# A change to a kernel

A Trainium2 kernel in raw Bass. Each change is traced through the code before it is run; then its result is given, and at the end why.

## The inputs

From the reference program:

~~~python
D_MODEL = 1024
BATCH = 1
SEQ = 512
DEPTH = 1
CHUNK = 64
POOL_GROUPS = 4
POOL_WINDOWS = (2, 4, 8, 16)
POOL_WIDTH = D_MODEL // 2
POOL_GROUP_DIM = POOL_WIDTH // POOL_GROUPS
SB_HEAD_DIM = 64
SB_HEADS = D_MODEL // 128
SB_WIDTH = SB_HEADS * SB_HEAD_DIM
SB_BLOCK = 128
MEM_LEN = 256
X_HEADS = 4
X_HEAD_DIM = D_MODEL // 16
X_WIDTH = X_HEADS * X_HEAD_DIM
N_BRANCHES = 3
D_FF = -(-8 * D_MODEL // (3 * 256)) * 256
RMS_EPS = 1e-6
IN_WIDTH = POOL_WIDTH + 3 * SB_WIDTH + X_WIDTH + N_BRANCHES * D_MODEL
DEPTH_2 = 2
N_MIXERS = 2
N_HGRN_LAYERS = (DEPTH_2 + 1) // 2
N_MLA_LAYERS = DEPTH_2 // 2
HGRN_EXPAND = 128
HGRN_HEADS = D_MODEL // HGRN_EXPAND
HGRN_VDIM = D_MODEL // HGRN_HEADS
HGRN_CHUNK = 64
MLA_HEADS = D_MODEL // 128
MLA_NOPE = 128
MLA_ROPE = 64
MLA_QK_HEAD = MLA_NOPE + MLA_ROPE
MLA_V_HEAD = 128
MLA_Q_LORA = D_MODEL // 4
MLA_KV_LORA = D_MODEL // 4
ROPE_THETA = 10000.0
Q_BLOCK = 128
D_FF_2 = 2816
FFN_CONV = 3
_drawn_inputs = setup_inputs
def setup_inputs(seed=0):
    out = dict(first_inputs(seed))
    for name, value in second_inputs(seed + 1).items():
        if name != "x":
            out[name + "_2"] = value
    return out
def setup_inputs(seed=0):
    import zlib
    import numpy as np
    out = dict(_drawn_inputs(seed))
    spreads = {}
    factors = {'pool_scale': 3.601,
     'norm_mem': 8.0,
     'norm_mix_post': 3.002,
     'norm_ffn_pre': 2.834,
     'norm_ffn_post': 4.221,
     'norm_mix_2': 5.392,
     'norm_ffn_2': 4.335,
     'hgrn_out_norm_2': 7.423,
     'mla_q_a_norm_2': 8.0,
     'mla_kv_a_norm_2': 8.0,
     'mla_q_norm_2': 8.0,
     'mla_k_norm_2': 8.0,
     'ffn_conv_b_2': 8.0}
    for name, (base, spread) in spreads.items():
        noise = np.random.default_rng([zlib.crc32(name.encode()), seed]).standard_normal(out[name].shape)
        drawn = base * np.exp(spread * noise) if base else spread * noise
        out[name] = __import__('jax').numpy.asarray(drawn.astype(out[name].dtype))
    for name, factor in factors.items():
        out[name] = (out[name] * factor).astype(out[name].dtype)
    return out
~~~

## The kernel

This version passes the check below. Parts that the changes do not touch are left out, as marked.

~~~python
from contextlib import ExitStack
import numpy as np
import concourse.bass as bass
from concourse import mybir
P = 128
S = 512
D = 1024
KD = D // P
M = 256
FF = 2816
NFF = FF // P
GROUPS = (12, NFF - 12)
EPS = 1e-6
NEG = -1.0e30
TB = S // P
TILE = S
# ... lines 17 to 24 left out
LEVELS = (64, 32, 16, 8, 4, 2, 1)
ZOFF = (0, 512, 1024, 896)
ZW = 1280
# ... lines 28 to 52 left out
    def mark(self, *event):
        self.n += 1
        assert self.table.setdefault(event, self.n) == self.n, event
        return self.sem, 1
    def at(self, *event):
        return self.sem, self.table[event] if self.counted else 0
class NoInstruction:
    def then_inc(self, sem, by):
        return self
# ... lines 62 to 71 left out
    def wait_ge(self, sem, value):
        if self.real and self.met.get(id(sem), 0) < value:
            self.met[id(sem)] = value
            self.op.wait_ge(sem, value)
# ... lines 76 to 79 left out
class Memory:
# ... lines 81 to 95 left out
        self.rstd = sb("rstd", TILE)
# ... lines 97 to 100 left out
        self.T = Signal(sem("s_tensor_done"))
        self.A = Signal(sem("s_scalar_done"))
        self.V = Signal(sem("s_vector_done"))
# ... lines 104 to 106 left out
        self.s_lo = sem("s_weights_low")
# ... lines 108 to 117 left out
    def col(self, name, k=0, n=1):
        c = COL[name] + k
        return self.par[:, c:c + n]
    def gb(self, b, w=512, off=0):
        return self.g_bank[:, b * 512 + off:b * 512 + off + w]
    def ab(self, b, w=512, off=0):
        return self.a_bank[:, b * 512 + off:b * 512 + off + w]
    def bank(self, b, w=512):
# ... lines 126 to 152 left out
def unit_of(m, *event):
    return m.U.table[event] - 1
def high_to(m, s, u):
    while s.unit <= min(u, m.n_units - 1):
        high(m, s)
# ... lines 158 to 167 left out
        ins = t.op.matmul(out, m.wh[:, c:c + P], xl, start=False, stop=stop and n == len(pairs) - 1,
                          skip_group_check=True)
# ... lines 170 to 175 left out
        ins = products(m, t, out, base, pairs, start=q == 0, stop=q == 3)
# ... lines 177 to 189 left out
def pe_wide(m, t, kb, events, xh, xl, bank=None, half=()):
    bank = bank or m.gb
# ... lines 192 to 194 left out
        ins = products(m, t, tokens(bank(b), half), base, [(kb, tokens(xh[:, sl], half), tokens(xl[:, sl], half))],
                       start=kb == 0 and half != (1,), stop=kb == KD - 1)
# ... lines 197 to 203 left out
    s.op.activation(out, ps, ACT.Ln, bias=m.col("eps"), scale=1.0 / size).then_inc(*m.A.mark(*event, "ln"))
    s.wait_ge(*m.A.at(*event, "ln"))
    s.op.activation(out, out, ACT.Exp, scale=-0.5).then_inc(*m.A.mark(*event))
def pe_split_sum(m, t, event, out, ones, parts):
    for n, x in enumerate(parts):
        ins = t.op.matmul(out, ones, x, start=n == 0, stop=n == 1, skip_group_check=True)
    ins.then_inc(*m.T.mark(*event))
def act_operand(m, s, stage, j, src, hi, gain, width=TILE):
    s.op.activation(hi, src, ACT.Identity, scale=gain).then_inc(*m.A.mark(stage, "high", j))
    act_square(m, s, stage, j, src, width)
def act_square(m, s, stage, j, src, width=TILE):
# ... lines 215 to 224 left out
def dve_operand(m, v, stage, j, src, hi, lo, gain, width=TILE):
# ... lines 226 to 240 left out
def pe_norm_start(m, t, stage, events):
    if stage == "hgrn":
        t.wait_ge(*m.A.at("ffn0out", "rstd", 1))
    for kb, half in pieces(stage):
# ... lines 245 to 247 left out
        pe_wide(m, t, kb, events, m.nh, m.nl, half=half)
# ... lines 249 to 267 left out
def act_norm_start(m, s, stage, first):
    first = unit_of(m, *first)
    high_to(m, s, first + WIDE + (3 if stage == "ffn0" else 1))
    s.tables(LOGEXP)
    s.wait_ge(*m.T.at(stage, "total"))
    act_rstd(m, s, (stage, "rstd"), m.rstd[:, :], m.ab(3), D)
    if not stage.startswith("ffn"):
        high_to(m, s, first + 2 * WIDE - (stage == "hgrn"))
        s.ahead = True
def dve_scaled(m, v, dst, ps, scale=1.0):
    if scale == 1.0:
# ... lines 279 to 284 stand in the diff
    ins.then_inc(*m.T.mark(*event))
MEMORY_PARTS = ((0, 2), (2, 4), (4, 8))
def memory_part(j):
    return [a <= j < b for a, b in MEMORY_PARTS].index(True)
def memory_tiles(m, j):
    mem = m.big[:, 4 * TILE:8 * TILE]
# ... lines 291 to 296 stand in the diff
        for kb in range(KD):
            if j == 0:
                t.wait_ge(*m.V.at("first", "low"))
                if kb == KD // 2:
                    take_unit(m, t)
            _, hi, lo = memory_tiles(m, kb)
            t.wait_ge(*m.V.at("mem", "low", kb))
            ins = products(m, t, m.ab(j // 2, M, (j % 2) * M), base, [(kb, hi, lo)], start=kb == 0 and j % 2 == 0,
# ... lines 305 to 319 left out
def act_start(m, s):
    def highs(stage, tiles):
        for j in tiles:
            (src, hi, _), gain = start_tile(m, stage, j)
            s.wait_ge(*((m.s_x[j // 2], 16) if stage == "in" else (m.s_mem[memory_part(j)], 16)))
            s.op.activation(hi, src, ACT.Identity, scale=gain).then_inc(*m.A.mark(stage, "high", j))
# ... lines 326 to 333 left out
    for half in range(2):
        sl = slice(half * UNIT // 2, (half + 1) * UNIT // 2)
        ins = s.op.activation(m.wh[:, sl], m.raw[:, sl], ACT.Copy)
        if half == 0:
            ins.then_inc(*m.A.mark("first", "high"))
# ... lines 339 to 352 left out
def dve_start(m, v):
# ... lines 354 to 357 left out
    def weights(units):
        for u in units:
            sl = slice(u % SLOTS * UNIT, (u % SLOTS + 1) * UNIT)
            v.wait_ge(m.s_hi, u + 1)
            v.op.tensor_tensor(m.wl[:, sl], m.raw[:, sl], m.wh[:, sl].bitcast(F32), ALU.subtract).then_inc(m.s_lo, 1)
    def sums(stage, out):
        for j in range(1, KD):
            v.wait_ge(*m.A.at(stage, "square", j))
            if j > 1:
# ... lines 367 to 372 stand in the diff
    lows("mem", range(1))
    sl = slice(UNIT // 2, UNIT)
    v.wait_ge(m.s_hi, 1)
    v.op.tensor_tensor(m.wl[:, sl], m.raw[:, sl], m.wh[:, sl].bitcast(F32), ALU.subtract).then_inc(m.s_lo, 1)
# ... lines 377 to 384 left out
def dve_memory_values(m, v):
    v.wait_ge(*m.A.at("mem", "rstd"))
# ... lines 387 to 393 left out
def act_memory_values(m, s):
    s.wait_ge(*m.T.at("mem", "values"))
    s.op.activation(m.big[:, 4 * M:6 * M], m.ab(2), ACT.Copy).then_inc(*m.A.mark("mem", "values"))
# ... lines 397 to 400 left out
    src, dst = p, a
    for _ in range(g + 1):
        src, dst = dst, (b if dst is a else a)
    return p, a, b, src, dst
def pe_pool(m, t, g):
    bank = pool_bank(g)
    *_, src, _ = pool_tiles(m, g)
    t.wait_ge(*m.V.at("pool", "mixed", g))
    t.op.matmul(m.gb(bank), m.col("w_mix", g * P, P), src, start=True, stop=True).then_inc(*m.T.mark("pool", g))
# ... lines 410 to 413 left out
    s.op.activation(dst, m.gb(pool_bank(g)), ACT.Identity, scale=m.col("pool_scale", g))\
# ... lines 415 to 433 left out
    src, dst = p, a
# ... lines 435 to 441 left out
        src, dst = dst, (b if dst is a else a)
# ... lines 443 to 450 left out
def pe_cross(m, t):
    keys, vals, xq, prob, pt = cross_tiles(m)
    def tile(tb, half):
        bank = pool_bank(tb + 1)
# ... lines 455 to 460 left out
    def scores(tb):
# ... lines 462 to 472 left out
    for tb in range(TB):
# ... lines 474 to 515 left out
def act_cross(m, s):
    _, _, _, prob, pt = cross_tiles(m)
# ... lines 518 to 525 left out
    for tb in range(TB):
# ... lines 527 to 529 left out
        for h in range(4):
            ins = s.op.activation(prob[:, h * M:(h + 1) * M], m.a_bank[:, h * M:(h + 1) * M], ACT.Exp,
                                  bias=nb[:, h:h + 1], scale=0.125, accum_out=sm[:, h:h + 1])
# ... lines 533 to 572 left out
    for tb in range(TB):
# ... lines 574 to 609 left out
        ins = s.op.activation(stick_stacks(m, hh)[1][rows[0 if own else 1], :], q[rows[0], :], ACT.Copy)
# ... lines 611 to 616 left out
        ins = s.op.activation(stick_stacks(m, hh)[0][own, :], k[own, :], ACT.Copy)
# ... lines 618 to 633 left out
        ins = v.op.tensor_tensor(keys[other, :], k[own, :], keys[own, :].bitcast(F32), ALU.subtract)
# ... lines 635 to 656 left out
        ins = t.op.matmul(zb[:, ZOFF[kb]:ZOFF[kb] + P], ident, mask, start=False, stop=False, skip_group_check=True)
# ... lines 658 to 682 left out
    for half in range(2):
# ... lines 684 to 730 left out
    s.op.activation(x, x, ACT.Exp, scale=-1.0).then_inc(*m.A.mark("stick", "exp", i, hh))
    s.wait_ge(*m.A.at("stick", "exp", i, hh))
    s.op.activation(x, x, ACT.Ln, bias=m.col("one")).then_inc(*m.A.mark("stick", "ln", i, hh))
# ... lines 734 to 744 left out
def act_stick(m, s, i):
    vtok = stick_tiles(m)[3]
    keep = [m.rstd2, m.ss[:, :]]
    first = unit_of(m, "stick", "v", i) - 2
# ... lines 749 to 887 left out
def pe_project_mix(m, t):
    hi, lo = m.bigr[:, 0:8 * TILE], m.bigr[:, 8 * TILE:16 * TILE]
# ... lines 890 to 896 left out
    for half in range(2):
# ... lines 898 to 912 left out
def pe_half_total(m, t, stage, half):
    t.wait_ge(*m.V.at(stage, "sum", KD - 1, half))
    pe_sum_over_partitions(m, t, (stage, "total", half), half_total(m, stage, half), tokens(m.ss[:, :], (half,)))
# ... lines 916 to 928 left out
def act_project_mix(m, s):
    first = unit_of(m, "mixed", 0)
# ... lines 931 to 953 left out
    return m.bank(j) if stage == "hgrn" and j >= WIDE else m.big_tile(j)
def act_post_norm(m, s, before, stage, gain):
    late = fourth_unit(m, stage)
    for n, (j, half) in enumerate(pieces(stage)):
        src, hi, _ = residual_tile(m, j)
        s.wait_ge(*m.V.at(stage, "residual", j, *half))
        s.op.activation(tokens(hi, half), tokens(src, half), ACT.Identity, scale=m.col(gain, j))\
# ... lines 961 to 983 left out
def dve_last_branch(m, v, post_gain):
    j, h, f = KD - 1, residual_tile(m, KD - 1)[0], m.big_tile(KD - 1)
    for half in ((0,), (1,)):
        v.op.scalar_tensor_tensor(out=tokens(f, half), in0=last_mixed(m, *half), scalar=m.col(post_gain, j),
                                  in1=tokens(m.rstd2, half), op0=ALU.mult, op1=ALU.mult)\
            .then_inc(*m.V.mark("ffn0", "branch", j, *half))
    v.wait_ge(*m.V.at("ffn0", "branch", j, 1))
    v.op.tensor_tensor(h, h, f, ALU.add).then_inc(*m.V.mark("ffn0", "residual", j))
def dve_post_norm(m, v, before, stage, post_gain, gain):
    todo = pieces(stage)
    def low(j, half):
        if stage == "hgrn" and j >= GPSIMD_LOWS:
            return
        src, hi, lo = (tokens(x, half) for x in residual_tile(m, j))
        v.wait_ge(*m.A.at(*piece_event(stage, "high", j, half)))
        v.op.scalar_tensor_tensor(out=lo, in0=src, scalar=m.col(gain, j), in1=hi.bitcast(F32), op0=ALU.mult,
                                  op1=ALU.subtract).then_inc(*m.V.mark(*piece_event(stage, "low", j, half)))
    if stage == "ffn0":
        low(*todo[0])
    for n, (j, half) in enumerate(todo):
# ... lines 1004 to 1012 left out
    if stage == "ffn0":
        dve_unit_low(m, v, fourth_unit(m, stage))
    if stage == "hgrn":
        for j in range(1, VECTOR_SUMS + 1):
# ... lines 1017 to 1019 left out
            v.op.tensor_tensor(m.ss[:, :], m.ss[:, :], square_place(m, j), ALU.add).then_inc(*m.V.mark(stage, "sum", j))
    else:
        for j in range(1, KD):
            dve_square_sum(m, v, stage, j)
# ... lines 1024 to 1030 stand in the diff
    v.wait_ge(m.s_lo, u)
    v.op.tensor_tensor(m.wl[:, sl], m.raw[:, sl], m.wh[:, sl].bitcast(F32), ALU.subtract).then_inc(m.s_lo, 1)
def ffn_first(n, g, idx, half):
# ... lines 1034 to 1044 left out
def pe_down_bank_free(m, t, n, g, b):
# ... lines 1046 to 1050 left out
    elif g:
        t.wait_ge(*m.A.at(stage, "kept", 0, b))
    else:
        t.wait_ge(*m.A.at(stage, "rstd"))
# ... lines 1055 to 1113 left out
def act_ffn(m, s, n):
# ... lines 1115 to 1119 left out
    for g, count in enumerate(GROUPS):
        s.tables(SILU)
        for idx in range(count):
            for half in range(2):
                y, c = ffn_y(m, n, idx, half), 22 * half + tile0 + idx
                s.wait_ge(*m.V.at(stage, "scaled", g, idx, half))
                if n:
# ... lines 1127 to 1130 left out
                    s.op.activation(y, m.sq_tile(half), ACT.Identity, bias=m.col(f"conv_b{n - 1}", c),
                                    scale=m.col(f"conv_w{n - 1}", 88 + c)).then_inc(*m.A.mark(stage, "tap2", g, idx, half))
# ... lines 1133 to 1148 left out
        for j in range(KD):
            if n == 0 and g == 0:
                s.wait_ge(*ffn_out(m, stage, g, j))
                s.op.activation(m.big_tile(j), m.bank(j), ACT.Copy).then_inc(*m.A.mark(stage, "kept", g, j))
# ... lines 1153 to 1161 left out
            elif n == 1 and g:
                h, hi, _ = residual_tile(m, j)
# ... lines 1164 to 1167 left out
        for half in range(2):
            act_half_rstd(m, s, "ffn0out", half)
def dve_ffn(m, v, n):
# ... lines 1171 to 1175 left out
    for g, count in enumerate(GROUPS):
        for idx in range(count):
# ... lines 1178 to 1180 left out
            for half in range(2):
# ... lines 1182 to 1185 left out
                if n:
# ... lines 1187 to 1191 left out
                    v.op.scalar_tensor_tensor(out=y[:, 2:S], in0=u[:, 0:S - 2], scalar=w(0), in1=y[:, 2:S], op0=ALU.mult,
                                              op1=ALU.add).then_inc(*m.V.mark(stage, "tap0", g, idx, half))
# ... lines 1194 to 1196 left out
            hi, lo = ffn_operand(m, idx)
            v.wait_ge(*m.A.at(stage, "high", g, idx))
            v.op.tensor_tensor(lo, x, hi.bitcast(F32), ALU.subtract).then_inc(*m.V.mark(stage, "low", g, idx))
        if n == 1 and g == 0:
            dve_rope(m, v)
        for j in range(KD):
            f, (h, _, _) = m.big_tile(j), residual_tile(m, j)
            if n == 0 and g:
                out = branch_tile(m, "hgrn", j)
                v.wait_ge(*ffn_out(m, stage, g, j))
                v.wait_ge(*m.A.at(stage, "kept", 0, KD - 1))
                if j < KD - 1:
                    v.op.tensor_tensor(out, f, m.bank(j), ALU.add).then_inc(*m.V.mark(stage, "kept", g, j))
# ... lines 1210 to 1215 left out
            elif n:
# ... lines 1217 to 1219 left out
                v.op.tensor_tensor(h, h, m.bank(j), ALU.add).then_inc(*m.V.mark(stage, "residual", g, j))
        tile0 += count
def dve_last_kept(m, v):
    f, ps = m.big_tile(KD - 1), m.bank(KD - 1)
    for half in range(2):
        out = tokens(ps, (half,))
        v.op.tensor_tensor(out, tokens(f, (half,)), out, ALU.add).then_inc(*m.V.mark("ffn0", "kept", 1, KD - 1, half))
        if half == 0:
            dve_square_sum(m, v, "ffn0out", KD - 2)
            dve_half_sum(m, v, "ffn0out", 0)
# ... lines 1230 to 1237 stand in the diff
    v.op.tensor_tensor(h, h, ps, ALU.add).then_inc(*m.V.mark(stage, "residual", j))
    for k in ((j - 1,) if j < KD - 1 else (j - 1, j)):
        if k >= 0:
            src, hi, lo = residual_tile(m, k)
            dve_operand(m, v, stage, k, src, hi, lo, m.col(gain, k))
def pe_fourth_tile(m, t, stage, tile, quarters):
# ... lines 1244 to 1246 left out
    ins = products(m, t, m.gb(3), base, pairs, start=not begun, stop=begun)
    if begun:
        ins.then_inc(*m.U.mark(stage, "projected", WIDE))
# ... lines 1250 to 1253 left out
        pe_tile(m, t, (stage, "projected", j), m.gb(j % 4), *rest)
    for j in (4, 5, 6):
        t.wait_ge(*m.V.at(stage, "residual", j))
def act_project_out(m, s, stage, gain):
    first = unit_of(m, stage, "projected", 0)
    for j in range(KD):
        high_to(m, s, first + max(j + 3, 4))
        h, hi, _ = residual_tile(m, j)
# ... lines 1262 to 1266 left out
def dve_raw_bounds(m, v):
    raw = m.col("hgrn_lb", 0, 8)
    v.op.tensor_tensor(m.small[:, 24:32], raw, raw, ALU.subtract).then_inc(*m.V.mark("bounds", "raw"))
# ... lines 1270 to 1312 left out
def pe_attend(m, t, i):
    x = Head(m, i)
    bank = out_bank(m, i)
# ... lines 1316 to 1324 left out
        ins = t.op.matmul(bank[:, (c + 1) * P:(c + 1) * P + b - a], x.vtok[:, c * P:(c + 1) * P], x.cross[:, a:b], start=False,
                          stop=c == 2, skip_group_check=True)
# ... lines 1327 to 1329 left out
def pe_finish(m, t, i):
    hi, lo, ones = head_squares(m)
# ... lines 1332 to 1367 left out
    for kk, qq, out, first in ((kb[:, 0:P], qf[:, P:2 * P], 0, 1), (x.k0, qf[:, 2 * P:3 * P], 128, 0),
                               (x.k0, x.q3, 256, 0), (kb[:, P:2 * P], qf[:, 2 * P:3 * P], 384, 0),
                               (kb[:, P:2 * P], x.q3, 512, 1), (kb[:, 2 * P:3 * P], qf[:, 3 * P:4 * P], 640, 0)):
        ins = t.op.matmul(m.ab(1, P, out), kk, qq, start=bool(first), stop=False, skip_group_check=True)
    ins.then_inc(*m.T.mark("hgrn", "cross", i))
def pe_head(m, t, i):
# ... lines 1374 to 1378 left out
        pe_tile(m, t, ("hgrn", "f", i + 1), f_bank(m, i + 1), m.nh, m.nl)
    def q_tile(quarters):
        t.wait_ge(*(m.A.at("hgrn", "o", i - 1) if i else m.V.at("hgrn", "q", 0)))
        pe_tile(m, t, ("hgrn", "q", i + 1), m.gb(1), m.nh, m.nl, quarters)
# ... lines 1383 to 1385 left out
        pe_tile(m, t, ("hgrn", "g", i), m.gb(3), m.nh, m.nl, quarters)
    def v_tile(quarters):
        t.wait_ge(*m.A.at("hgrn", "vtok", i))
        pe_tile(m, t, ("hgrn", "v", i + 1), m.gb(2), m.nh, m.nl, quarters)
# ... lines 1390 to 1430 left out
    for n in range(4, len(LEVELS)):
# ... lines 1432 to 1434 left out
                pe_project_step(m, t, n - 1)
        elif i:
# ... lines 1437 to 1442 stand in the diff
        t.wait_ge(*m.A.at("hgrn", "o", KD - 2))
        t.wait_ge(*m.A.at("hgrn", "vtok", KD - 1))
    pe_wide(m, t, kb, [("ffn1", "projected", j) for j in range(WIDE)], m.bigr[:, 0:8 * TILE], m.bigr[:, 8 * TILE:16 * TILE])
# ... lines 1446 to 1458 left out
def act_attend(m, s, i):
# ... lines 1460 to 1465 left out
    s.op.activation(x.o, out_bank(m, i), ACT.Copy).then_inc(*m.A.mark("hgrn", "o", i))
    if i < KD - 1:
        s.wait_ge(*m.A.at("hgrn", "head_square", i))
        s.op.activation(head_squares(m)[0], m.ss[:, :], ACT.Copy).then_inc(*m.A.mark("hgrn", "square_high", i))
# ... lines 1470 to 1475 left out
def act_high_out(m, s, i):
    s.wait_ge(*m.V.at("hgrn", "gated", i))
    s.op.activation(m.high_tile(i), Head(m).o, ACT.Copy).then_inc(*m.A.mark("hgrn", "high_out", i))
# ... lines 1479 to 1486 left out
    s.op.activation(tmp, tmp, ACT.Exp, scale=-1.0).then_inc(*m.A.mark("hgrn", "f_exp", i))
    s.wait_ge(*m.A.at("hgrn", "f_exp", i))
    s.op.activation(tmp, tmp, ACT.Ln, bias=m.col("one")).then_inc(*m.A.mark("hgrn", "f_ln", i))
    s.wait_ge(*m.A.at("hgrn", "f_ln", i))
    s.op.activation(tmp, tmp, ACT.Exp, scale=-1.0).then_inc(*m.A.mark("hgrn", "f", i))
# ... lines 1492 to 1499 left out
    s.op.activation(tile, tile, ACT.Silu).then_inc(*m.A.mark("hgrn", what, i))
# ... lines 1501 to 1563 left out
    before = level_before(i, n, 4)
# ... lines 1565 to 1567 left out
    v.op.tensor_tensor(x1, g1, mid, ALU.subtract).then_inc(*m.V.mark("hgrn", "distances", i, n))
# ... lines 1569 to 1574 left out
    v.op.tensor_tensor(xs, xs, left_and_right(x.pair, w), ALU.mult).then_inc(*m.V.mark("hgrn", "factors", i, n))
# ... lines 1576 to 1594 left out
    v.op.tensor_scalar(x.key, x.tmp, -1.0, 1.0, ALU.mult, ALU.add).then_inc(*m.V.mark("hgrn", "key", i))
    v.op.tensor_scalar(x.tmp, x.tmp, 2.0 ** -63, None, ALU.max).then_inc(*m.V.mark("hgrn", "forget", i))
# ... lines 1597 to 1633 left out
    v.op.tensor_tensor(x.o, x.o, x.sg, ALU.mult).then_inc(*m.V.mark("hgrn", "gated", i))
# ... lines 1635 to 1641 left out
    v.op.tensor_tensor(x.qf, x.qs, x.eg, ALU.mult).then_inc(*m.V.mark("hgrn", "qf", i))
    v.wait_ge(*m.A.at("hgrn", "to_end", i))
    v.op.tensor_tensor(x.kb, x.kb, x.key, ALU.mult).then_inc(*m.V.mark("hgrn", "decayed", i))
# ... lines 1645 to 1648 left out
def dve_head_square_low(m, v, i):
    hi, lo, _ = head_squares(m)
# ... lines 1651 to 1653 left out
    v.op.tensor_tensor(lo, m.ss[:, :], hi.bitcast(F32), ALU.subtract).then_inc(*m.V.mark("hgrn", "square_low", i))
# ... lines 1655 to 1670 left out
    v.op.tensor_tensor(blocks(x.kb), end, blocks(x.cum), ALU.subtract).then_inc(*m.V.mark("hgrn", "to_end", i))
# ... lines 1672 to 1731 left out
def dve_rope(m, v):
# ... lines 1733 to 1747 left out
    v.op.tensor_scalar(k, k, magic, None, ALU.subtract).then_inc(*m.V.mark("rope", "reduced", 0))
# ... lines 1749 to 1757 left out
    v.op.tensor_scalar(cos, cos, -2.0, 1.0, ALU.mult, ALU.add).then_inc(*m.V.mark("rope"))
MLA_SIZE = 192
R64 = slice(0, 64)
SOFF = (896, 1024, 512, 0)
class Latent:
    def __init__(self, m, h=0):
        t = m.big_tile
        self.kr, self.krsq, self.krot = t(0), t(1), t(2)
        self.qrr, self.kn, self.krn = t(5 + h % 2), t(7), t(9)
        parts = lambda k: (m.nh[:, k * TILE:(k + 1) * TILE], m.nl[:, k * TILE:(k + 1) * TILE])
        self.q_parts, self.k_parts, self.kr_parts = parts(1 + h % 2), parts(5), parts(6)
# ... lines 1769 to 1774 stand in the diff
        self.squares = [t(5), t(6), t(3), t(4)]
        self.values = [m.rstd2, m.rstd[:, :], t(8), t(10), t(0), t(17), m.sq_tile(1), m.col("scan_keep", 0, S)]
        self.probs = [m.big[:, 12 * TILE + o:12 * TILE + o + w] for o, w in ((0, 128), (128, 256), (384, 384), (768, 512))]
        self.pt = m.big[:, 12 * TILE + ZW:12 * TILE + 2 * ZW]
        self.ident, self.mask = m.nl[:, 0:P], m.nl[:, P:2 * P]
        self.high = lambda k: m.high_tile(k)
        self.low = lambda k: m.high_tile(4 + k)
R128 = slice(64, 128)
def pe_latent(m, t):
    x = Latent(m)
    def total(j, bank, src):
# ... lines 1786 to 1794 left out
def act_latent_rstd(m, s, j, out, bank):
    s.wait_ge(*m.T.at("mla", "total_in", j))
    s.op.activation(out, m.ab(bank), ACT.Ln, bias=m.col("eps2"), scale=1.0 / 256).then_inc(*m.A.mark("mla", "ln_in", j))
    s.wait_ge(*m.A.at("mla", "ln_in", j))
    s.op.activation(out, out, ACT.Exp, scale=-0.5).then_inc(*m.A.mark("mla", "rstd_in", j))
def act_latent(m, s):
    x = Latent(m)
    first = unit_of(m, "mla", "in", 0)
# ... lines 1803 to 1807 left out
    def parts(j):
        s.wait_ge(*m.V.at("mla", "normed_in", j))
        s.op.activation(x.high(j), x.latent[j], ACT.Copy).then_inc(*m.A.mark("mla", "high_in", j))
# ... lines 1811 to 1829 left out
def dve_latent(m, v):
# ... lines 1831 to 1862 left out
    v.wait_ge(*m.A.at("mla", "rstd"))
# ... lines 1864 to 1873 left out
def act_key_rope(m, s):
    x = Latent(m)
    s.wait_ge(*m.T.at("mla", "key_rope"))
    s.op.activation(x.krot, m.gb(3), ACT.Copy).then_inc(*m.A.mark("mla", "key_rope"))
# ... lines 1878 to 1880 left out
def pe_front(m, t, h):
    x = Latent(m)
# ... lines 1883 to 1888 stand in the diff
        else:
            t.wait_ge(*m.V.at("mla", "normed_in", FRONT_BANK[name]))
# ... lines 1891 to 1894 left out
def act_front(m, s, h):
    x = Latent(m, h)
    for name in front_order(h):
        s.wait_ge(*m.U.at("mla", "front", name, h))
        if name == "k":
            if h:
                s.wait_ge(*m.T.at("mla", "total_k", h - 1))
            s.op.activation(x.sqk, m.gb(2), ACT.Square).then_inc(*m.A.mark("mla", "square_k", h))
        elif name == "q":
# ... lines 1904 to 1949 stand in the diff
    x = Latent(m, h)
    s.wait_ge(*m.T.at("mla", "total_k", h))
    s.wait_ge(*(m.V.at("mla", "k_rope", h - 1) if h else m.V.at("mla", "normed_in", 3)))
    act_rstd(m, s, ("mla", "rstd_k", h), x.rk, m.gb(3), MLA_SIZE)
# ... lines 1954 to 1960 stand in the diff
    x = Latent(m, h)
    v.wait_ge(*m.A.at("mla", "rstd_k", h))
    v.op.scalar_tensor_tensor(out=x.kn, in0=m.gb(2), scalar=m.col("g_k", 0), in1=x.rk, op0=ALU.mult, op1=ALU.mult)\
# ... lines 1964 to 1966 left out
    v.op.tensor_tensor(x.krn, x.krot, x.rk, ALU.mult).then_inc(*m.V.mark("mla", "k_rope", h))
def act_rotary_high(m, s, h):
    x = Latent(m, h)
    s.wait_ge(*m.V.at("mla", "r_sum", h))
    if h > 1:
        s.wait_ge(*m.T.at("mla", "scores", h - 2, 1))
    s.op.activation(x.r_stack[R64, :], x.qrr[R64, :], ACT.Copy).then_inc(*m.A.mark("mla", "r_high", h))
def dve_rotary_low(m, v, h):
    x = Latent(m, h)
    v.wait_ge(*m.A.at("mla", "r_high", h))
    v.op.tensor_tensor(x.r_stack[R128, :], x.qrr[R64, :], x.r_stack[R64, :].bitcast(F32), ALU.subtract)\
        .then_inc(*m.V.mark("mla", "r_low", h))
def act_key_high(m, s, h):
    x = Latent(m, h)
    if h:
        s.wait_ge(*m.T.at("mla", "scores", h - 1, 1))
    s.wait_ge(*m.V.at("mla", "normed", h))
# ... lines 1984 to 1994 stand in the diff
    for tb in blocks:
        bank = m.ab(tb)
        if half:
            t.wait_ge(*m.A.at("mla", "values", half - 1, tb))
# ... lines 1999 to 2002 left out
        else:
            t.wait_ge(*m.A.at("mla", "rstd"))
        t.wait_ge(*m.V.at("mla", "low_in", 3))
        for kb in range(2):
            c = base + kb * 4 * P
            hi, lo = (part(2 + kb)[:, tb * P:(tb + 1) * P] for part in (x.high, x.low))
            t.op.matmul(bank, hi, m.wh[:, c:c + 4 * P], start=kb == 0, stop=False, skip_group_check=True)
            t.op.matmul(bank, lo, m.wh[:, c:c + 4 * P], start=False, stop=False, skip_group_check=True)
            ins = t.op.matmul(bank, hi, m.wl[:, c:c + 4 * P], start=False, stop=kb == 1, skip_group_check=True)
        ins.then_inc(*(m.U if tb == TB - 1 else m.T).mark("mla", "values", half, tb))
    if TB - 1 in blocks:
        t.unit += 1
def act_values(m, s, half, blocks):
    x = Latent(m)
    for tb in blocks:
        s.wait_ge(*(m.U if tb == TB - 1 else m.T).at("mla", "values", half, tb))
        s.op.activation(x.values[4 * half + tb], m.ab(tb), ACT.Copy)\
            .then_inc(*m.A.mark("mla", "values", half, tb))
def pe_scores(m, t, h):
    x = Latent(m, h)
# ... lines 2023 to 2029 stand in the diff
    for qb in (3, 2, 0, 1):
        n = (qb + 1) * P
# ... lines 2032 to 2037 stand in the diff
        t.op.matmul(out, q_lo[:, qb * P:n], k_hi[:, 0:n], start=False, stop=False, skip_group_check=True)
        for keys in x.kr_parts:
            t.op.matmul(out, x.r_stack[:, qb * P:n], keys[:, 0:n], start=False, stop=False, skip_group_check=True)
        ins = t.op.matmul(m.ab(0, P, SOFF[qb] + qb * P), x.ident, x.mask, start=False, stop=True, skip_group_check=True)
        if qb != 2:
            ins.then_inc(*m.T.mark("mla", "scores", h, qb))
def act_softmax(m, s, h):
    x = Latent(m, h)
    nb, sm = m.small[:, 4:8], m.small[:, 8:12]
    for qb in (3, 2, 0, 1):
        s.wait_ge(*m.V.at("mla", "bias", h, 0 if qb == 2 else qb))
        if h:
            s.wait_ge(*m.T.at("mla", "probs", h - 1))
        s.op.activation(x.probs[qb], m.ab(0, (qb + 1) * P, SOFF[qb]), ACT.Exp, bias=nb[:, qb:qb + 1],
                        scale=x.rq[:, qb:qb + 1], accum_out=sm[:, qb:qb + 1]).then_inc(*m.A.mark("mla", "exp", h, qb))
def dve_maxima(m, v, h):
    x = Latent(m, h)
    mx, nb = (m.small[:, o:o + TB] for o in (0, 4))
    v.wait_ge(*m.A.at("mla", "rq", h))
    for qb in (3, 2, 0, 1):
        v.wait_ge(*m.T.at("mla", "scores", h, 0 if qb == 2 else qb))
        v.op.tensor_reduce(mx[:, qb:qb + 1], m.ab(0, (qb + 1) * P, SOFF[qb]), AX_X, ALU.max)\
            .then_inc(*m.V.mark("mla", "max", h, qb))
        v.wait_ge(*m.V.at("mla", "max", h, qb))
        v.op.scalar_tensor_tensor(out=nb[:, qb:qb + 1], in0=mx[:, qb:qb + 1], scalar=-1.0, in1=x.rq[:, qb:qb + 1],
                                  op0=ALU.mult, op1=ALU.mult).then_inc(*m.V.mark("mla", "bias", h, qb))
# ... lines 2064 to 2072 left out
def pe_probs(m, t, h):
    x = Latent(m)
    t.wait_ge(*m.V.at("mla", "probs", h))
    for qb in range(TB):
        for kb in range(qb + 1):
            ins = t.op.transpose(m.ab(0, P, ZOFF[kb] + (qb - kb) * P), x.probs[qb][:, kb * P:(kb + 1) * P],
                                 m.col("ident", 0, P))
    ins.then_inc(*m.T.mark("mla", "probs", h))
def act_probs(m, s, h):
    x = Latent(m)
# ... lines 2083 to 2093 stand in the diff
                          start=kb == 0, stop=kb == 3, skip_group_check=True)
    ins.then_inc(*m.T.mark("mla", "out", h))
def act_keep(m, s, h):
    s.wait_ge(*m.T.at("mla", "out", h))
    s.op.activation(m.high_tile(8 + h), m.ab(3), ACT.Copy).then_inc(*m.A.mark("mla", "kept", h))
def dve_keep(m, v, h):
    v.wait_ge(*m.A.at("mla", "kept", h))
    v.op.tensor_tensor(m.high_tile(16 + h), m.ab(3), m.high_tile(8 + h).bitcast(F32), ALU.subtract)\
        .then_inc(*m.V.mark("mla", "kept", h))
# ... lines 2103 to 2109 stand in the diff
def pe_heads(m, t):
    pe_front(m, t, 0)
    pe_key_rope(m, t)
# ... lines 2113 to 2141 left out
def act_heads(m, s):
# ... lines 2143 to 2157 left out
    projected = unit_of(m, "ffn2", "projected", 0)
    for h in range(KD):
        if h + 2 < KD:
            high_to(m, s, unit_of(m, "mla", "front", "r", h + 2))
        act_softmax(m, s, h)
        if h:
            act_keep(m, s, h - 1)
        else:
# ... lines 2166 to 2173 stand in the diff
            act_front(m, s, h + 2)
        if h == KD - 3:
            high_to(m, s, projected + 1)
        act_probs(m, s, h)
        if h == KD - 3:
            high_to(m, s, projected + 2)
        if h + 2 < KD:
            act_stats(m, s, h + 2)
            act_rotary_high(m, s, h + 2)
    act_keep(m, s, KD - 1)
# ... lines 2184 to 2194 stand in the diff
        if h < KD - 1:
            dve_keys(m, v, h + 1)
        dve_softmax(m, v, h)
        if h:
# ... lines 2199 to 2207 stand in the diff
    pe_memory(m, t)
    pe_norm_start(m, t, "in", [("cross", "q", 0), ("cross", "q", 1), ("pool", 0)])
# ... lines 2210 to 2257 left out
def gpsimd_lows(m, g, stage):
    for j in range(GPSIMD_LOWS, KD):
        _, hi, lo = residual_tile(m, j)
        g.wait_ge(*m.A.at(stage, "scaled", j))
        g.op.tensor_tensor(lo, scaled_tile(m, j), hi.bitcast(F32), ALU.subtract).then_inc(*m.G.mark(stage, "low", j))
def gpsimd_program(m, g):
    by_vector = units_by_vector(m)
    g.wait_ge(m.s_lo, START_UNITS)
    for u in range(START_UNITS, m.n_units):
# ... lines 2267 to 2269 left out
        if u == fourth_unit(m, "hgrn"):
            gpsimd_lows(m, g, "hgrn")
        j, w = u % SLOTS, UNIT_S if short_unit(m, u) else UNIT
        a, b = slice(j * UNIT, j * UNIT + w // 2), slice(j * UNIT + w // 2, j * UNIT + w)
# ... lines 2274 to 2280 stand in the diff
        j, w = u % SLOTS, UNIT_S if short_unit(m, u) else UNIT
        short, k = unit_source(m, u)
# ... lines 2283 to 2288 left out
        if u == 0:
            for k, (a, b) in enumerate(MEMORY_PARTS):
# ... lines 2291 to 2299 left out
    for j in range(KD):
        sl = slice(j * TILE, (j + 1) * TILE)
        q.wait_ge(*m.V.at("ffn2", "residual", 1, j))
        q.op.dma_start(m.dram_out[:, sl], m.h[:, sl]).then_inc(m.s_out, 16)
    q.wait_ge(m.s_out, 16 * KD)
def weight_units(w):
# ... lines 2306 to 2351 left out
    values = kv.reshape(-1, KD, 2, P)[:, :, 1].reshape(-1, D)
# ... lines 2353 to 2361 left out
def parameters(w):
# ... lines 2363 to 2388 left out
    levels = [(r // (2 * w) == c // (2 * w)) & (r // w % 2 == 0) & (c // w % 2 == 1) for w in LEVELS]
# ... lines 2390 to 2458 left out
~~~

## The check

Each version is built for the chip and then run in the instruction-level simulator with its race detector on. The run must end, and the outputs must be finite and agree with the reference within bounds. A version can fail by a data race, a semaphore race, a deadlock, NaN or inf, wrong values, a read of memory that it has not written, or a refusal by the build. The simulator fills memory that was never written with NaN and refuses most reads of bytes that still belong to an earlier tile. The race detector takes semaphore waits and drains, with what follows from them, as order. Queue order serves between TensorE's matmuls and transposes, except in the row-tile case below; on another engine it does not order a compute instruction's write after an earlier compute instruction's read, whatever the distance. It also counts as data races, when nothing orders them, two engines on one PSUM bank and 32-partition quadrant, reads included; two matmuls from different row tiles of one tiling mode into one bank and quadrant; and two Pool instructions in which different Q7 cores both read or both write the same 16 partitions, the cores being counted from each operand's start partition. A wait on an engine's compute instruction covers its earlier compute instructions. Most reads of SBUF or PSUM bytes last written under another tensor's name are refused, padding included.

## Change 1, to the kernel above

~~~diff
--- before.py
+++ after.py
@@ -279,6 +279,13 @@
         return v.op.tensor_tensor(dst, ps, m.rstd[:, 0:dst.shape[1]], ALU.mult)
     return v.op.scalar_tensor_tensor(out=dst, in0=ps, scalar=scale, in1=m.rstd[:, 0:dst.shape[1]], op0=ALU.mult,
                                      op1=ALU.mult)
+def pe_keep_busy(m, t, bank, widths):
+    for w in widths:
+        t.op.matmul(bank[:, 0:w], m.col("ones", 0, P), m.col("levels", 0, w), start=True, stop=True)
+def pe_first_busy(m, t):
+    t.wait_ge(*m.V.at("first", "zeros"))
+    for w in (512, 512, 512, 256):
+        t.op.matmul(m.gb(3, w), m.rstd[:, 0:P], m.rstd[:, 0:w], start=True, stop=True)
 def pe_to_tokens(m, t, event, bank, src, blocks):
     for b in range(blocks):
         ins = t.op.transpose(bank[:, b * P:(b + 1) * P], src[:, b * P:(b + 1) * P], m.col("ident", 0, P))
@@ -291,6 +298,7 @@
     sl, lo = slice(j * M, (j + 1) * M), slice((KD + j) * M, (KD + j + 1) * M)
     return mem[:, sl], m.bigr[:, sl], m.bigr[:, lo]
 def pe_memory(m, t):
+    pe_first_busy(m, t)
     t.wait_ge(m.s_gains, 16)
     for j in range(4):
         base = take_unit(m, t) if j else 0
@@ -367,6 +375,7 @@
                 v.wait_ge(*m.V.at(stage, "sum", j - 1))
             v.op.tensor_tensor(out, out if j > 1 else start_square(m, stage, 0), start_square(m, stage, j), ALU.add)\
                 .then_inc(*m.V.mark(stage, "sum", j))
+    v.op.memset(m.rstd[:, :], 0.0).then_inc(*m.V.mark("first", "zeros"))
     sl = slice(0, UNIT // 2)
     v.wait_ge(*m.A.at("first", "high"))
     v.op.tensor_tensor(m.wl[:, sl], m.raw[:, sl], m.wh[:, sl].bitcast(F32), ALU.subtract).then_inc(*m.V.mark("first", "low"))
@@ -1024,7 +1033,8 @@
 def fourth_unit(m, stage):
     return unit_of(m, *(("ffn0", "up", 0, 0, 0) if stage == "ffn0" else ("hgrn", "f", 0))) + WIDE
 def units_by_vector(m):
-    return fourth_unit(m, "ffn0"), fourth_unit(m, "hgrn") - 1, unit_of(m, "mla", "values", 1, TB - 1)
+    return (fourth_unit(m, "ffn0"), fourth_unit(m, "hgrn") - 1, unit_of(m, "mla", "values", 1, TB - 1),
+            unit_of(m, "ffn2", "projected", 1))
 def dve_unit_low(m, v, u):
     sl = slice(u % SLOTS * UNIT, (u % SLOTS + 1) * UNIT)
     v.wait_ge(m.s_hi, u + 1)
@@ -1230,8 +1240,12 @@
     dve_half_sum(m, v, "ffn0out", 1)
     dve_unit_low(m, v, fourth_unit(m, "hgrn") - 1)
 def pe_post_ffn(m, t):
-    for half in range(2):
-        pe_half_total(m, t, "ffn0out", half)
+    t.wait_ge(*m.V.at("ffn0", "kept", 1, 1))
+    pe_keep_busy(m, t, m.gb(1), (512, 256))
+    pe_half_total(m, t, "ffn0out", 0)
+    pe_keep_busy(m, t, m.gb(1), (128,))
+    pe_half_total(m, t, "ffn0out", 1)
+    pe_keep_busy(m, t, m.gb(1), (512, 512, 256))
 def dve_residual(m, v, stage, j, ps, out, gain):
     h, _, _ = residual_tile(m, j)
     v.wait_ge(*out)
@@ -1437,6 +1451,8 @@
             v_tile((0, 1) if n == 4 else (n - 3,))
         elif n < 6:
             v_tile((n - 2,))
+        if i == 0 and n in (4, 6):
+            pe_keep_busy(m, t, m.gb(0), (512, 512) if n == 4 else (512, 512, 512))
 def pe_project_step(m, t, kb):
     t.wait_ge(*m.V.at("hgrn", "low_out", kb))
     if kb == 0:
@@ -1769,6 +1785,7 @@
         self.r_stack = m.nh[:, (3 + h % 2) * TILE:(4 + h % 2) * TILE]
         self.rk, self.stack, self.table = t(11), t(17), t(18)
         self.rq = m.small[:, 52 + 4 * (h % 2):56 + 4 * (h % 2)]
+        self.total_q = m.gb(0, TB) if h < 2 else m.ab(3, TB)
         self.factor_q, self.factor_kv = m.rstd2, t(11)
         self.sqq, self.sqk, self.sqr = m.ss[:, :], m.sq_tile(0), self.krsq
         self.latent = [t(12 + k) for k in range(4)]
@@ -1883,6 +1900,8 @@
     for name in front_order(h):
         base = take_unit(m, t)
         blk0 = 2 if name == "k" else 0
+        if h and name == "q":
+            t.wait_ge(*m.V.at("mla", "q_low", h - 1))
         if h:
             t.wait_ge(*{"q": m.A.at("mla", "rq", h - 1), "r": m.V.at("mla", "rotated", h - 1),
                         "k": m.V.at("mla", "normed", h - 1)}[name])
@@ -1904,46 +1923,48 @@
             if h:
                 s.wait_ge(*m.T.at("mla", "total_q", h - 1))
             s.op.activation(x.sqq, m.gb(0), ACT.Square).then_inc(*m.A.mark("mla", "square_q", h))
-            if h > 1:
-                s.wait_ge(*m.T.at("mla", "scores", h - 2, 1))
-            s.op.activation(x.q_parts[0], m.gb(0), ACT.Identity, scale=m.col("g_q", 0)).then_inc(*m.A.mark("mla", "q", h))
         else:
             if h:
                 s.wait_ge(*m.V.at("mla", "sum_q", h - 1))
             s.op.activation(x.sqr[R128, :], m.gb(1)[R128, :], ACT.Square).then_inc(*m.A.mark("mla", "square_r", h))
+    if h > 1:
+        s.wait_ge(*m.T.at("mla", "scores", h - 2, 1))
+    s.op.activation(x.q_parts[0], m.gb(0), ACT.Identity, scale=m.col("g_q", 0)).then_inc(*m.A.mark("mla", "q", h))
+def dve_sum_k(m, v, h):
+    x = Latent(m, h)
+    v.wait_ge(*m.A.at("mla", "square_k", h))
+    v.wait_ge(*m.A.at("mla", "square_kr"))
+    v.op.tensor_tensor(x.sqk[R64, :], x.sqk[R64, :], x.krsq[R64, :], ALU.add).then_inc(*m.V.mark("mla", "sum_k", h))
+def dve_sum_q(m, v, h):
+    x = Latent(m, h)
+    v.wait_ge(*m.A.at("mla", "square_r", h))
+    v.wait_ge(*m.A.at("mla", "square_q", h))
+    v.op.tensor_tensor(x.sqq[R128, :], x.sqq[R128, :], x.sqr[R128, :], ALU.add).then_inc(*m.V.mark("mla", "sum_q", h))
 def dve_front(m, v, h):
     x = Latent(m, h)
-    def sum_k():
-        v.wait_ge(*m.A.at("mla", "square_k", h))
-        v.wait_ge(*m.A.at("mla", "square_kr"))
-        v.op.tensor_tensor(x.sqk[R64, :], x.sqk[R64, :], x.krsq[R64, :], ALU.add).then_inc(*m.V.mark("mla", "sum_k", h))
-    if h:
-        sum_k()
     hi, lo = x.q_parts
     v.wait_ge(*m.A.at("mla", "q", h))
     v.op.scalar_tensor_tensor(out=lo, in0=m.gb(0), scalar=m.col("g_q", 0), in1=hi.bitcast(F32), op0=ALU.mult,
                               op1=ALU.subtract).then_inc(*m.V.mark("mla", "q_low", h))
-    v.wait_ge(*m.A.at("mla", "square_r", h))
-    v.wait_ge(*m.A.at("mla", "square_q", h))
-    v.op.tensor_tensor(x.sqq[R128, :], x.sqq[R128, :], x.sqr[R128, :], ALU.add).then_inc(*m.V.mark("mla", "sum_q", h))
     if h == 0:
         v.wait_ge(*m.V.at("rope"))
     v.op.scalar_tensor_tensor(out=x.qrr, in0=m.gb(1), scalar=m.col("g_q", 1), in1=x.table, op0=ALU.mult, op1=ALU.mult)\
         .then_inc(*m.V.mark("mla", "rotated", h))
     v.wait_ge(*m.V.at("mla", "rotated", h))
     v.op.tensor_tensor(x.qrr[R64, :], x.qrr[R64, :], x.qrr[R128, :], ALU.add).then_inc(*m.V.mark("mla", "r_sum", h))
-    if h == 0:
-        sum_k()
 def pe_stats(m, t, h):
-    x = Latent(m)
+    x = Latent(m, h)
     t.wait_ge(*m.V.at("mla", "sum_k", h))
     t.wait_ge(*(m.A.at("mla", "rstd_k", h - 1) if h else m.A.at("mla", "key_rope")))
     pe_sum_over_partitions(m, t, ("mla", "total_k", h), m.gb(3), x.sqk)
     t.wait_ge(*m.V.at("mla", "sum_q", h))
-    t.wait_ge(*m.V.at("mla", "q_low", h))
+    if h < 2:
+        t.wait_ge(*m.V.at("mla", "q_low", h))
+    else:
+        t.wait_ge(*(m.V.at("mla", "kept", h - 3) if h > 2 else m.A.at("mla", "values", 1, TB - 1)))
     for tb in range(TB):
         for o in range(0, P, 32):
-            ins = t.op.matmul(m.gb(0, 1, tb)[o:o + 32, :], x.sqq[:, tb * P + o:tb * P + o + 32], m.col("ones"), start=tb == 0,
+            ins = t.op.matmul(x.total_q[o:o + 32, tb:tb + 1], x.sqq[:, tb * P + o:tb * P + o + 32], m.col("ones"), start=tb == 0,
                               stop=tb == TB - 1, skip_group_check=True)
     ins.then_inc(*m.T.mark("mla", "total_q", h))
 def act_stats(m, s, h):
@@ -1954,7 +1975,7 @@
     s.wait_ge(*m.T.at("mla", "total_q", h))
     if h > 1:
         s.wait_ge(*m.A.at("mla", "exp", h - 2, 1))
-    s.op.activation(x.rq, m.gb(0, TB), ACT.Ln, bias=m.col("eps192")).then_inc(*m.A.mark("mla", "ln_q", h))
+    s.op.activation(x.rq, x.total_q, ACT.Ln, bias=m.col("eps192")).then_inc(*m.A.mark("mla", "ln_q", h))
     s.wait_ge(*m.A.at("mla", "ln_q", h))
     s.op.activation(x.rq, x.rq, ACT.Exp, scale=-0.5).then_inc(*m.A.mark("mla", "rq", h))
 def dve_keys(m, v, h):
@@ -1984,11 +2005,11 @@
     s.op.activation(x.k_parts[0], x.kn, ACT.Copy).then_inc(*m.A.mark("mla", "k_high", h, 0))
     s.wait_ge(*m.V.at("mla", "k_rope", h))
     s.op.activation(x.kr_parts[0], x.krn, ACT.Copy).then_inc(*m.A.mark("mla", "k_high", h, 1))
-def dve_key_low(m, v, h):
+def dve_key_low(m, v, h, n):
     x = Latent(m, h)
-    for n, (src, (hi, lo)) in enumerate(((x.kn, x.k_parts), (x.krn, x.kr_parts))):
-        v.wait_ge(*m.A.at("mla", "k_high", h, n))
-        v.op.tensor_tensor(lo, src, hi.bitcast(F32), ALU.subtract).then_inc(*m.V.mark("mla", "k_low", h, n))
+    src, (hi, lo) = ((x.kn, x.k_parts), (x.krn, x.kr_parts))[n]
+    v.wait_ge(*m.A.at("mla", "k_high", h, n))
+    v.op.tensor_tensor(lo, src, hi.bitcast(F32), ALU.subtract).then_inc(*m.V.mark("mla", "k_low", h, n))
 def pe_values(m, t, half, blocks):
     x = Latent(m)
     base = take_unit(m, t)
@@ -2023,7 +2044,7 @@
     t.wait_ge(*m.V.at("mla", "k_low", h, 1))
     t.wait_ge(*m.V.at("mla", "r_low", h))
     if h:
-        t.wait_ge(*m.A.at("mla", "pt", h - 1))
+        t.wait_ge(*m.A.at("mla", "pt_first", h - 1))
     else:
         t.wait_ge(*m.A.at("mla", "values", 1, 1))
         t.wait_ge(*m.A.at("mla", "matrices"))
@@ -2032,6 +2053,8 @@
         out = m.ab(0, n, SOFF[qb])
         if h == 0 and qb == 1:
             t.wait_ge(*m.A.at("mla", "values", 1, TB - 2))
+        if h and qb == 2:
+            t.wait_ge(*m.A.at("mla", "pt", h - 1))
         (q_hi, q_lo), (k_hi, k_lo) = x.q_parts, x.k_parts
         t.op.matmul(out, q_hi[:, qb * P:n], k_hi[:, 0:n], start=qb != 0, stop=False, skip_group_check=True)
         t.op.matmul(out, q_hi[:, qb * P:n], k_lo[:, 0:n], start=False, stop=False, skip_group_check=True)
@@ -2083,11 +2106,14 @@
     s.wait_ge(*m.T.at("mla", "probs", h))
     if h:
         s.wait_ge(*m.T.at("mla", "out", h - 1))
-    s.op.activation(x.pt, m.ab(0, ZW), ACT.Copy).then_inc(*m.A.mark("mla", "pt", h))
+    s.op.activation(x.pt[:, 0:512], m.ab(0, 512), ACT.Copy).then_inc(*m.A.mark("mla", "pt_first", h))
+    s.op.activation(x.pt[:, 512:ZW], m.ab(0, ZW - 512, 512), ACT.Copy).then_inc(*m.A.mark("mla", "pt", h))
 def pe_out(m, t, h):
     x = Latent(m)
     t.wait_ge(*m.A.at("mla", "pt", h))
     t.wait_ge(*(m.V.at("mla", "kept", h - 1) if h else m.A.at("mla", "values", 1, TB - 1)))
+    if h + 2 < KD:
+        t.wait_ge(*m.A.at("mla", "rq", h + 2))
     for kb in range(TB):
         w = S - kb * P
         ins = t.op.matmul(m.ab(3, w, kb * P), x.values[4 * (h // 4) + kb][:, h % 4 * P:(h % 4 + 1) * P], x.pt[:, ZOFF[kb]:ZOFF[kb] + w],
@@ -2103,7 +2129,8 @@
 def pe_latent_step(m, t, kb):
     t.wait_ge(*m.V.at("mla", "kept", kb))
     if kb == 0:
-        t.wait_ge(*m.A.at("mla", "rq", KD - 1))
+        t.wait_ge(*m.V.at("mla", "q_low", KD - 1))
+        t.wait_ge(*m.V.at("mla", "rotated", KD - 1))
         t.wait_ge(*m.V.at("mla", "normed", KD - 1))
     pe_wide(m, t, kb, [("ffn2", "projected", j) for j in range(WIDE)], m.bigr[:, 8 * TILE:16 * TILE],
             m.bigr[:, 16 * TILE:24 * TILE])
@@ -2166,8 +2193,6 @@
             act_values(m, s, 1, (3,))
         if h < KD - 1:
             act_key_high(m, s, h + 1)
-        if h == KD - 3:
-            high_to(m, s, projected)
         if h == KD - 1:
             high_to(m, s, projected + 3)
         if h + 2 < KD:
@@ -2184,11 +2209,16 @@
     high_to(m, s, unit_of(m, "ffn2", "projected", 2) + 3)
     act_project_out(m, s, "ffn2", "g_ffn2_1")
 def dve_heads(m, v):
+    dve_sum_q(m, v, 0)
     dve_front(m, v, 0)
+    dve_sum_k(m, v, 0)
     dve_keys(m, v, 0)
     dve_rotary_low(m, v, 0)
-    dve_key_low(m, v, 0)
+    dve_key_low(m, v, 0, 0)
+    dve_key_low(m, v, 0, 1)
     dve_unit_low(m, v, unit_of(m, "mla", "values", 1, TB - 1))
+    dve_sum_k(m, v, 1)
+    dve_sum_q(m, v, 1)
     dve_front(m, v, 1)
     for h in range(KD):
         dve_maxima(m, v, h)
@@ -2199,9 +2229,18 @@
             dve_keep(m, v, h - 1)
         if h < KD - 1:
             dve_rotary_low(m, v, h + 1)
-            dve_key_low(m, v, h + 1)
+        if h + 2 < KD:
+            dve_sum_k(m, v, h + 2)
+        if h < KD - 1:
+            dve_key_low(m, v, h + 1, 0)
+        if h + 2 < KD:
+            dve_sum_q(m, v, h + 2)
+        if h < KD - 1:
+            dve_key_low(m, v, h + 1, 1)
         if h + 2 < KD:
             dve_front(m, v, h + 2)
+        if h == KD - 3:
+            dve_unit_low(m, v, unit_of(m, "ffn2", "projected", 1))
     dve_keep(m, v, KD - 1)
     dve_project_out(m, v, "ffn2", "g_ffn2_1")
 def tensor_program(m, t):
@@ -2274,7 +2313,7 @@
         g.wait_ge(m.s_hi, u + 1)
         g.op.tensor_tensor(m.wl[:, a], m.raw[:, a], m.wh[:, a].bitcast(F32), ALU.subtract)
         g.op.tensor_tensor(m.wl[:, b], m.raw[:, b], m.wh[:, b].bitcast(F32), ALU.subtract).then_inc(m.s_lo, 1)
-INPUT_BEHIND = {3: (0,), 6: (1,), 7: (2,), 8: (3,)}
+INPUT_BEHIND = {3: (0,), 4: (1,), 7: (2,), 8: (3,)}
 def sync_program(m, q):
     q.op.dma_start(m.par[:, 0:FIRST_COLS], m.dram_par[:, 0:FIRST_COLS]).then_inc(m.s_gains, 16)
     for u in range(m.n_units):
~~~

### Trace

1. Hunks in diff order.
- `pe_keep_busy` multiplies `ones` by `levels` into a given bank. `pe_first_busy` multiplies zeroed `m.rstd` into `gb(3)` four times.
- `pe_memory` calls the latter first. `dve_start` gains a memset of `m.rstd`, marked V ("first","zeros").
- `units_by_vector` gains the unit of ("ffn2","projected",1).
- `pe_post_ffn` fills `gb(1)` around the two half totals. `pe_head` fills `gb(0)` for i=0, n=4 and 6.
- `Latent.total_q` is `gb(0)` for h<2 and `ab(3)` columns 0:4 otherwise.
- `pe_front` gains a wait on `q_low`, and the ScalarE q copy moves to the end of `act_front`.
- Vector sums are split out. `pe_stats` and `act_stats` use `total_q`.
- `dve_key_low` is split by n. `pe_scores` waits `pt_first`, then `pt` at qb 2. `act_probs` copies in two pieces. `pe_out` waits `rq` h+2.
- `pe_latent_step` changes waits, `high_to(projected)` is removed, and `dve_heads` is reordered. `INPUT_BEHIND` moves input 1 from unit 6 to unit 4.

2. First filler. Who writes `m.rstd` before TensorE reads it? The memset does, over all of `m.rstd[:, :]`, and `t.wait_ge(*m.V.at("first", "zeros"))` orders it. The reads are 128 and at most 512 columns, inside TILE=512. A norm's rstd write in `act_norm_start` waits a TensorE total, issued after the filler, so it is ordered behind the reads. `gb(3)` takes only TensorE writes here, and each fits one bank. The memset is to SBUF, which is legal.

3. Filler in `pe_post_ffn`. Is `gb(1)` free? `v.op.tensor_tensor(out, f, m.bank(j), ALU.add)` with g=1, j=1 is the last visible read of bank 1, and the filler waits ("kept",1,1). The hgrn residual stays in `m.bank(j)` only for `j >= WIDE`. The wide products take the default `m.gb`, which agrees with banks 0 to 2 being free. The bank of `half_total` is in left-out lines, so a collision with its ScalarE reader is not shown either way. The later writer of `gb(1)` is TensorE again, with its own start.

4. Filler in `pe_head`. For i=0, q goes to `gb(1)`, v to `gb(2)` and g to `gb(3)`. `f_bank(m, 1)` is left out; if it were `gb(0)`, the filler could destroy f of head 1. The printed lines do not settle this. At the last head, `pe_project_step` takes the wide banks, which is compatible with `gb(0)` being spare. The `ones` and `levels` columns are loaded by parameter DMAs; the wait for `levels` is left out.

5. New `total_q` in `ab(3)`. Its other users in the heads are the values product of tb=3 with its ScalarE read, `out` of each head, and the keep reads. For h=2 the wait is A ("values",1,3), after ScalarE has read `ab(3)`. For h=3 it is V kept 0; for h=7, V kept 4. `dve_keep` itself waits `act_keep`, so both readers of the earlier `out` are covered. Afterwards `pe_out(h)` waits `rq` h+2, so out 0 follows the reading of total 2, and out 5 that of total 7. For h=6 and 7 no total is pending.

6. Does the written-bit rule hold there? Per the Trainium skill's PSUM page, `first_mm` clears bank × quadrant bits. Four output slices `[o:o+32]` cover the quadrants; tb=0 starts each, and tb=1 to 3 land on clear bits and overwrite. `out` next starts with width 512 at kb=0. All four column tiles use the full 128 rows, so no different row tiles meet. Sound.

7. Could `pe_out(h)` waiting `rq` h+2 lock? It needs `pe_stats(h+2)` earlier on TensorE. ScalarE runs probs(h), then stats(h+2), then keep(h) in the next trip, so it permits either TensorE order. The body of `pe_heads` is left out. The wait `kept h-3` inside stats(h) means kept h-1 for stats(h+2), the value available before out(h), so the added waits fit stats-before-out. With that order, stats(h+2) needs V sum_q(h+2), which follows `dve_keep(h-1)`; no cycle appears. The order itself is unproved.

8. Moved q copy. `gb(0)` is read by ScalarE square, then the q copy, then Vector `q_low`, which waits A ("q",h). The next q tile waits `q_low` h-1, so all three readers end first. Without that new wait, `rq` h-1 would no longer imply `q_low` for h-1≥2. The buffer `q_parts` alternates on h%2, and the wait on scores h-2, qb 1, the last of (3,2,0,1), frees it. For h=0 and 1, `total_q` in `gb(0)` still waits `q_low`, and the next q tile waits `rq`.

9. `gb(1)`: ScalarE squares r, Vector `sum_q` waits that square, and `rotated` follows on Vector with the wait already met. The engines never read the bank together. `sqr` is rewritten after V sum_q h-1, `sqq` after total_q h-1, and `sqk` after total_k h-1.

10. Vector order for h=0: maxima 0, keys 1, softmax 0, rotary_low 1, sum_k 2, key_low(1,0), sum_q 2, key_low(1,1), front 2. Can sum_k 2 stall key_low 1 for ever? It needs front tile 2, then ScalarE `act_front(2)`. TensorE scores 1 waits key_low 1 and also A pt_first 0, which ScalarE issues only after `act_front(2)`. So TensorE had to issue front 2 before scores 1 already. Front 2 needs q_low 1, rotated 1, normed 1 and rq 1, all earlier. The last trips, h=6 and 7, skip the h+2 parts; h=7 skips the h+1 parts too.

11. Split probs copy. The first piece reads columns 0:512, bank 0; the second 512:1280, banks 1 and 2. `pe_scores` qb 3 writes SOFF 0, width 512, with its mask at 384:512: bank 0 only. Before qb 2 at 512 it waits `pt`. qb 0 at 896 and qb 1 at 1024 follow. Older readers of bank 0, the maxima and exps of h-1, precede `pt_first` through the T probs wait. `pe_out` waits `pt`, the later ScalarE instruction, which covers the first.

12. `pe_latent_step` at kb 0 writes `gb(0)` to `gb(2)`. `q_low` 7 covers bank 0, whose total has moved to `ab(3)`. `rotated` 7 follows sum_q 7 and so square_r 7. `normed` 7 waits `rstd_k` 7, which also covers the reader of `gb(3)`. The dropped `rq` 7 wait therefore leaves no printed reader open.

13. Unit projected+1 moves to Vector. After `act_front(7)` in trip h=5, ScalarE does `high_to(projected + 1)`, covering both units despite the removed call. Vector waits `s_hi` u+1 and `s_lo` u, then increments, as for the three earlier vector units. All front 7 tiles are consumed by then, because `act_front` waited them, so slot reuse does not close a cycle. The product has eight blocks of 128 columns, so a full unit is expected. GpSimd's skip lines are left out but receive `by_vector` as a tuple, so a fourth member is treated like the others. The unit after it needs GpSimd to wait for Vector's increment; that wait is in the left-out part.

14. `INPUT_BEHIND`: input 1 is issued earlier on the sync queue, and its readers wait `m.s_x[j // 2]`, one semaphore per piece. An earlier issue adds no visible cycle.

15. Weighing. No certain fault follows from the printed lines. Possible ones, the earliest first: `half_total` sharing `gb(1)`, `f_bank` sharing `gb(0)`, and the order of stats and out. The riskiest visible access is the total in `ab(3)`, closed by `t.wait_ge(*m.A.at("mla", "rq", h + 2))` and the wait on kept h-3. The forecast is a pass, with reserve for the unseen bank choices.

Verdict before the run: it passes the check (chance of passing: 77 in 100).

### Result

The version failed with a data race.

~~~text
RaceCondition: Serialization hazard (Vector (DVE) instruction with SBUF inputs in different quadrants then Vector (DVE) read through the second SBUF read interface): the earlier instruction is DVE instruction #1270 and engine DVE is only synchronized with DVE instructions through #1269 when the current instruction issues; the earlier instruction's two SBUF tensor inputs start in different quadrants (groups of 32 partitions), the current one has two SBUF tensor inputs or may run in a two-port perf mode (trn2: and reads a quadrant of the earlier one's second input), and the engine does not wait until it is empty before any instruction after the earlier one, the current one included: it can hang.
Earlier instruction:
I-6826 : DVE TensorTensor wait:S[s_vector_done]>=1079 out=[dt.float32@scratch_set+3072:[[10240, 64], [1, 512]]] in=[dt.float32@scratch_set+3072:[[10240, 64], [1, 512]], dt.float32@scratch_set+658432:[[10240, 64], [1, 512]]] op=AluOpType.add  update:S[s_vector_done]++1
Current instruction:
I-6829 : DVE TensorTensor wait:S[s_weights_low]>=268 out=[dt.float32r@weights_low_set:[[4096, 128], [1, 1024]]] in=[dt.float32@weights_raw_set:[[4096, 128], [1, 1024]], dt.float32@weights_high_set:[[4096, 128], [1, 1024]]] op=AluOpType.subtract  update:S[s_weights_low]++1
~~~

## Trying a fix

The message concerns two Vector instructions with no drain between them. The earlier one, #1270 (I-6826), adds `x.qrr[R64, :]` and `x.qrr[R128, :]`, inputs starting at partitions 0 and 64; offset 3072 is scratch tile 6, so `h` is odd. It is the last instruction of `dve_front(m, v, 7)`. The current one (I-6829), waiting for `s_weights_low` 268, subtracts 128-partition SBUF operands, so its second input shares partitions 64 to 127. The change's `dve_unit_low` at `h == KD - 3` set it off: its waits name only `s_hi` and `s_lo`, and Vector knows itself only through #1269, `rotated`. A repair must wait for `r_sum` 7. After the other fronts, `dve_maxima` waits its own maximum, and `dve_sum_k` 0 reads only partitions 0 to 63, so only this call needs it.

~~~diff
--- before.py
+++ after.py
@@ -2241,4 +2241,5 @@
             dve_front(m, v, h + 2)
         if h == KD - 3:
+            v.wait_ge(*m.V.at("mla", "r_sum", KD - 1))
             dve_unit_low(m, v, unit_of(m, "ffn2", "projected", 1))
     dve_keep(m, v, KD - 1)
~~~

The wait covers #1270 itself, so Vector has finished the add before the subtraction reads through its second input. The awaited instruction stands earlier on the same queue and depends on nothing later, so no cycle arises, and no count or space changes. What remains is a fault the stop hid: heads 6 and 7, the dropped `rq` 7 wait, and GpSimd's left-out wait after the new Vector unit. The printed waits cover the first two, so a pass is likely. Chance of passing: 88 in 100.

The patched version passed the check.

The run confirms that the wait for `r_sum` 7 removes the report and that no later fault shows; the patched version was not run on a chip. It cures the fault and adds only the order of that sum before the unit's subtraction. The try says that a repair must wait for `r_sum` 7, which is too strict: by the rule, an explicit drain or a held instruction after the sum would do as well. The wait could also stand at the end of `dve_front`, with more waits. For front 0 the reason given in the try stops at `dve_sum_k`; the two-input reads in `dve_keys` are covered by `rstd_k` 0, which follows `sum_k` 0.

## Why change 1 failed

The rule is the Trainium skill's, on its VectorE page: such a pair can hang unless a wait on the earlier instruction, an explicit drain or a held instruction comes after it, the later instruction included. The subtraction is not held: the sum's first input and output, and all operands of the subtraction, start in quadrant 0, and the sum has no pointer scalar. Before the change, `dve_maxima` followed each later front, and its wait on its own maximum came first. By the page's trn2 model, a chip could hang too; not run.

The trace in hindsight. Step 13 is incomplete. It says "Vector waits `s_hi` u+1 and `s_lo` u, then increments, as for the three earlier vector units." That is true of the waits, but they do not make the call safe at its new place. It checked semaphores and slots, and assumed that a working helper stays legal wherever it is called. It never set the new call beside its Vector neighbour. Step 10 lists the Vector order and stops at front 2 without naming the last instruction of `dve_front`.

Both instructions are in printed lines. So step 15 is false where it says "No certain fault follows from the printed lines", and the total in `ab(3)` that it calls the riskiest visible access is not what failed.

Steps 3, 4 and 7 left the banks of `half_total` and `f_bank` and the order of stats and out as possible faults. The patched version keeps those lines, and its run reported none of them. That settles nothing about the chip.

To carry over. When a Vector instruction is added or moved, look back on that queue for an instruction whose two SBUF tensor inputs start in different quadrants, and look forward if the added or moved instruction is itself one. Check that a wait covering it, an explicit drain or a held instruction comes before anything that reads a quadrant of its second input through the second read interface, or that this reader is itself held; waits on ScalarE's or GpSimd's progress need not cover it.
